# A change to a kernel

A Trainium2 kernel in Tile for eight cores. Each change is traced through the code before it is run; then its result is given, and at the end why.

## The inputs

From the reference program:

~~~python
D_MODEL = 1024
BATCH = 1
SEQ = 256
DEPTH = 1
CHUNK = 64
HEAD_DIM = 64
FOX_HEADS = 8
HGRN_HEADS = 8
FOX_WIDTH = FOX_HEADS * HEAD_DIM
HGRN_WIDTH = HGRN_HEADS * HEAD_DIM
N_BRANCHES = 2
Q_BLOCK = 128
N_EXPERTS = 16
N_GROUPS = 4
EXPERTS_PER_GROUP = N_EXPERTS // N_GROUPS
TOP_K = 2
D_EXPERT = D_MODEL
MOE_BLOCK = 512
LN_EPS = 1e-5
RMS_EPS = 1e-6
MASK_VALUE = -1e30
ALPHA = (2 * DEPTH) ** 0.25
BETA = (8 * DEPTH) ** -0.25
IN_SIZES = (FOX_WIDTH, FOX_WIDTH, FOX_WIDTH, FOX_HEADS, HGRN_WIDTH, HGRN_WIDTH, HGRN_WIDTH, HGRN_WIDTH, N_BRANCHES * D_MODEL)
N_IN = sum(IN_SIZES)
VALUE_SLOTS = (2, 6)
FOX_F_SLOT = 3
kernel_name = 'hybrid_fox_hgrn2_grouped_moe_deepnorm'
_drawn_inputs = setup_float32
def setup_float32(seed: int = 0) -> dict:
    key = jax.random.key(0)
    ks = jax.random.split(key, 24)
    nrm = jax.random.normal
    f32 = jnp.float32
    col_scale = jnp.concatenate([jnp.full((s,), BETA if i in VALUE_SLOTS else 1.0, f32) for i, s in enumerate(IN_SIZES)])
    fox_f_off = sum(IN_SIZES[:FOX_F_SLOT])
    b_in = 0.02 * nrm(ks[4], (DEPTH, N_IN), f32)
    b_in = b_in.at[:, fox_f_off:fox_f_off + FOX_HEADS].add(jnp.linspace(1.0, 4.0, FOX_HEADS))
    return {
        'x': nrm(ks[0], (BATCH, SEQ, D_MODEL), f32),
        'ln_in_g': 1.0 + 0.02 * nrm(ks[1], (D_MODEL,), f32),
        'ln_in_b': 0.02 * nrm(ks[2], (D_MODEL,), f32),
        'w_in': nrm(ks[3], (DEPTH, D_MODEL, N_IN), f32) * D_MODEL ** -0.5 * col_scale,
        'b_in': b_in,
        'w_fox_branch': nrm(ks[5], (DEPTH, FOX_WIDTH, D_MODEL), f32) * FOX_WIDTH ** -0.5 * BETA,
        'hgrn_lb_logits': 0.1 * nrm(ks[6], (DEPTH, HGRN_WIDTH), f32),
        'hgrn_norm_g': 1.0 + 0.02 * nrm(ks[7], (DEPTH, HGRN_WIDTH), f32),
        'w_hgrn_branch': nrm(ks[8], (DEPTH, HGRN_WIDTH, D_MODEL), f32) * HGRN_WIDTH ** -0.5 * BETA,
        'w_mix_out': nrm(ks[9], (DEPTH, D_MODEL, D_MODEL), f32) * D_MODEL ** -0.5 * BETA,
        'b_mix_out': 0.02 * nrm(ks[10], (DEPTH, D_MODEL), f32),
        'ln1_g': 1.0 + 0.02 * nrm(ks[11], (DEPTH, D_MODEL), f32),
        'ln1_b': 0.02 * nrm(ks[12], (DEPTH, D_MODEL), f32),
        'router_w': nrm(ks[13], (D_MODEL, N_EXPERTS), f32) * D_MODEL ** -0.5,
        'router_b': 0.01 * nrm(ks[14], (N_EXPERTS,), f32),
        'expert_w1': nrm(ks[15], (DEPTH, N_EXPERTS, D_MODEL, D_EXPERT), f32) * D_MODEL ** -0.5,
        'expert_w3': nrm(ks[16], (DEPTH, N_EXPERTS, D_MODEL, D_EXPERT), f32) * D_MODEL ** -0.5 * BETA,
        'expert_w2': nrm(ks[17], (DEPTH, N_EXPERTS, D_EXPERT, D_MODEL), f32) * D_EXPERT ** -0.5 * BETA,
        'ln2_g': 1.0 + 0.02 * nrm(ks[18], (DEPTH, D_MODEL), f32),
        'ln2_b': 0.02 * nrm(ks[19], (DEPTH, D_MODEL), f32),
    }
def setup_float32(seed=0):
    import zlib
    import numpy as np
    out = dict(_drawn_inputs(seed))
    spreads = {}
    factors = {'hgrn_norm_g': 22.971,
     'ln2_g': 24.3,
     'ln2_b': 23.848,
     'b_mix_out': 2.724,
     'router_b': 2.692}
    for name, (base, spread) in spreads.items():
        noise = np.random.default_rng([zlib.crc32(name.encode()), seed]).standard_normal(out[name].shape)
        drawn = base * np.exp(spread * noise) if base else spread * noise
        out[name] = __import__('jax').numpy.asarray(drawn.astype(out[name].dtype))
    for name, factor in factors.items():
        out[name] = (out[name] * factor).astype(out[name].dtype)
    return out
def setup_inputs():
    return {k: jnp.asarray(v).astype(jnp.bfloat16) for k, v in setup_float32(0).items()}
~~~

## The kernel

This version passes the check below.

~~~python
import ml_dtypes
import numpy as np
import concourse.bass as bass
from concourse import mybir
F32 = mybir.dt.float32
BF = mybir.dt.bfloat16
AF = mybir.ActivationFunctionType
OP = mybir.AluOpType
AX = mybir.AxisListType
GROUPS = [list(range(8))]
ALPHA = 2.0 ** 0.25
LN_EPS = 1e-5
RMS_EPS = 1e-6
CAP = 64
KORD = (0, 5, 1, 6, 2, 7, 3, 4)
WARM = 44
G1, G2, G3, G4 = 9, 16, 23, 25
PIECES = ((0, 512), (512, 768), (768, 1024))
ET = mybir.EngineType
LNEXP = "natural_log_exp_and_others"
ALL8 = ("core_a", "core_b", "hbm")
def input_shard_spec():
    return {
        "w_fox_branch": (None, None, ALL8),
        "w_hgrn_branch": (None, None, ALL8),
        "hgrn_norm_g": (None, ALL8),
        "w_mix_out": (None, ALL8, None),
        "expert_w1": (None, ALL8, None, None),
        "expert_w3": (None, ALL8, None, None),
        "expert_w2": (None, ALL8, None, None),
    }
def _consts():
    i = np.arange(128)
    r, c = i[:, None], i[None, :]
    cols = {}
    cols["U"] = (r <= c)
    levels = []
    masks = []
    for j in range(7):
        m = 64 >> j
        ref = (i // (2 * m)) * 2 * m + m - 1
        right = i > ref
        M = np.zeros((128, 128))
        for t in range(128):
            if right[t]:
                M[ref[t] + 1 : t + 1, t] = 1
            else:
                M[t + 1 : ref[t] + 1, t] = 1
        levels.append(M)
        tr = i[right]
        masks.append(((r // (2 * m)) == (tr[None, :] // (2 * m))) & (~right[:, None]))
    seq = [
        ("U", r <= c),
        ("L4", levels[4]), ("L5", levels[5]), ("L6", levels[6]),
        ("M70", r > c),
        ("L0", levels[0]), ("L1", levels[1]), ("L2", levels[2]), ("L3", levels[3]),
        ("LM", np.concatenate(masks, 1)),
        ("SU", r < c),
        ("MASK", np.where(c > r, -1e30, 0.0)),
        ("B64", ((r // 64) == (c // 64)) / 64.0),
        ("TOK", ((r % 32) == (c % 32)) / 1024.0),
        ("SEL", np.concatenate([((r % 16) == (np.arange(32)[None, :] - 16 * t)) for t in range(2)], 1)),
    ]
    off, arrs, o = {}, [], 0
    for n, a in seq:
        off[n] = o
        arrs.append(np.asarray(a, dtype=np.float64))
        o += a.shape[1]
    C = np.concatenate(arrs, 1).astype(ml_dtypes.bfloat16)
    ident = np.concatenate([np.eye(128), (np.arange(128)[:, None] == np.arange(128)[None, :] // 32)], 1).astype(ml_dtypes.bfloat16)
    own = np.zeros((8, 128, 2, 32))
    for s in range(8):
        for t in range(2):
            for p in range(16):
                tok = 32 * s + 16 * t + p
                own[s, tok % 128, tok // 128, 16 * t + p] = 1
    return off, C, ident, own.reshape(8, 128, 64).astype(ml_dtypes.bfloat16)
def kernel(tc, ins, outs):
    nc = tc.nc
    out = outs[0]
    PS = bass.MemoryType.PSUM
    off, Cn, identn, ownn = _consts()
    c_dram = nc.inline_tensor(Cn, name="kconst")
    i_dram = nc.inline_tensor(identn, name="kident")
    o_dram = nc.inline_tensor(ownn, name="kown")
    NC = Cn.shape[1]
    V, S, T, G = nc.vector, nc.scalar, nc.tensor, nc.gpsimd
    with (
        tc.tile_pool(name="sb", bufs=1) as sb,
        tc.tile_pool(name="ps", bufs=8, space=PS) as psp,
        tc.manual_schedule(engines={ET.PE, ET.Activation, ET.DVE, ET.SP}),
    ):
        def bank(name, dt=F32):
            return psp.tile([128, 512 if dt == F32 else 1024], dt, name=name, tag="b")
        S.preload_act_table_set(LNEXP)
        x = ins["x"]
        xs = sb.tile([128, 2, 1024], BF, name="xs")
        nc.sync.dma_start(out=xs[:, 0, :], in_=x[0, 0:128, :])
        nc.scalar.dma_start(out=xs[:, 1, :], in_=x[0, 128:256, :])
        ident = sb.tile([128, 256], BF, name="ident")
        nc.scalar.dma_start(out=ident[:], in_=i_dram[:, :])
        lnrow = sb.tile([16, 128], BF, name="lnrow")
        G.dma_start(out=lnrow[0:8, :], in_=ins["ln_in_g"].rearrange("(a b) -> a b", b=128))
        G.dma_start(out=lnrow[8:16, :], in_=ins["ln_in_b"].rearrange("(a b) -> a b", b=128))
        spid = nc.sync.partition_id()
        gpid = nc.gpsimd.partition_id()
        w_in = ins["w_in"]
        W = sb.tile([128, 8, 706], BF, name="W")
        bro = sb.tile([1, 706], BF, name="bro")
        b_in = ins["b_in"]
        V.memset(W[:, :, 193:194], 0.0)
        V.memset(bro[:, 449:450], 0.0)
        SEGS = ((2056, 2, 512, 64, 194), (1536, 1, 0, 1, 192), (1024, 1, 0, 64, 128), (1544, 2, 1536, 64, 322), (0, 2, 512, 64, 0), (3592, 2, 1024, 128, 450))
        def wload(base, nseg, step, n, dst):
            wv = w_in[0].rearrange("(k p) n -> p k n", p=128)
            for s in range(nseg):
                nc.sync.dma_start(
                    out=W[:, :, dst + s * n : dst + (s + 1) * n],
                    in_=wv[:, :, bass.ds(spid * n + (base + s * step), n)],
                )
        def bload(base, nseg, step, n, dst):
            src = b_in[:, bass.ds(gpid * n + base, (nseg - 1) * step + n)]
            if nseg > 1:
                src = bass.AP(src.tensor, src.offset, [src.ap[0], [step, nseg], [1, n]])
                G.dma_start(out=bro[:, dst : dst + nseg * n].rearrange("p (s n) -> p s n", s=nseg), in_=src)
            else:
                G.dma_start(out=bro[:, dst : dst + n], in_=src)
        for a in SEGS[:5]:
            wload(*a)
        for a in ((1544, 4, 512, 64, 192), (0, 3, 512, 64, 0), (1536, 1, 0, 1, 448), (3592, 2, 1024, 128, 450)):
            bload(*a)
        ngrow = sb.tile([1, 64], BF, name="ngrow")
        G.dma_start(out=ngrow[:], in_=ins["hgrn_norm_g"][:, :])
        vrow = sb.tile([4, 7, 256], BF, name="vrow")
        VN = ("ln_in_g", "ln_in_b", "b_mix_out", "ln1_g", "ln1_b", "ln2_g", "ln2_b")
        for i_, n in enumerate(VN):
            v = ins[n]
            v = (v if len(v.shape) == 1 else v[0]).rearrange("(q c) -> q c", q=4)
            G.dma_start(out=vrow[:, i_, :], in_=v)
        cst = sb.tile([128, NC], BF, name="cst")
        nc.sync.dma_start(out=cst[:], in_=c_dram[:, :])
        wload(*SEGS[5])
        own = sb.tile([128, 64], BF, name="own")
        nc.sync.dma_start(out=own[:], in_=o_dram[bass.ds(spid, 1), :, :].rearrange("o p f -> (o p) f"))
        WB = sb.tile([128, 8, 128], BF, name="WB")
        nc.sync.dma_start(out=WB[0:64], in_=ins["w_fox_branch"][0].rearrange("(r c) n -> c r n", c=64))
        nc.sync.dma_start(out=WB[64:128], in_=ins["w_hgrn_branch"][0].rearrange("(r c) n -> c r n", c=64))
        WM = sb.tile([128, 1024], BF, name="WM")
        nc.sync.dma_start(out=WM[:], in_=ins["w_mix_out"][0])
        RW = sb.tile([128, 8, 16], BF, name="RW")
        nc.sync.dma_start(out=RW[:], in_=ins["router_w"].rearrange("(k p) e -> p k e", p=128))
        rbrow = sb.tile([1, 16], BF, name="rbrow")
        nc.sync.dma_start(out=rbrow[:], in_=ins["router_b"].rearrange("(o e) -> o e", o=1))
        EW = {}
        chunks = []
        for nm in ("expert_w1", "expert_w3", "expert_w2"):
            for e in range(2):
                EW[nm, e] = sb.tile([128, 8, 1024], BF, name=f"{nm}_{e}")
        def wchunk(nm, e, k0, k1, c0, c1):
            src = ins[nm][0, e].rearrange("(k p) n -> p k n", p=128)
            ch = nc.sync.dma_start(out=EW[nm, e][:, k0:k1, c0:c1], in_=src[:, k0:k1, c0:c1])
            chunks.append(ch)
        plan = []
        for nm, e in (("expert_w1", 0), ("expert_w3", 0), ("expert_w1", 1), ("expert_w3", 1)):
            for k in range(8):
                plan.append((nm, e, k, k + 1, 0, 1024))
        for (c0, c1), ks in zip(PIECES, (((0, 4), (4, 8)), ((0, 8),), ((0, 4), (4, 8)))):
            for k, kn in ks:
                for e in range(2):
                    plan.append(("expert_w2", e, k, kn, c0, c1))
        def load_chunks(upto, *insts):
            first = len(chunks)
            for a in plan[first:upto]:
                wchunk(*a)
            for inst in insts if upto > first else ():
                tc.add_manual_dep(chunks[first].ins, inst.ins.name, mybir.DependencyInfo(mybir.DependencyClass.Sync, mybir.DependencyReason.DATA), reason="pace")
        load_chunks(G1)
        def cc(name, n=128):
            return cst[:, off[name] : off[name] + n]
        ones = sb.tile([128, 128], BF, name="ones")
        V.memset(ones[:], 1.0)
        eps_ln = sb.tile([128, 1], F32, name="eps_ln")
        V.memset(eps_ln[:], LN_EPS)
        eps_rms = sb.tile([128, 1], F32, name="eps_rms")
        V.memset(eps_rms[:], RMS_EPS)
        one_c = sb.tile([128, 1], F32, name="one_c")
        V.memset(one_c[:], 1.0)
        ones256 = sb.tile([1, 256], BF, name="ones256")
        V.memset(ones256[:], 1.0)
        vpid = nc.vector.partition_id()
        iot = sb.tile([128, CAP], F32, name="iot")
        G.iota(iot[:], [[1, CAP]], base=256, channel_multiplier=0, allow_small_or_imprecise_dtypes=True)
        def warm(n, ref=None):
            wp = bank("wp")
            for _ in range(n):
                T.matmul(wp[:, 0:128], ones[:], ones[:], start=True, stop=True)
        lnp = bank("lnp", BF)
        lngb = sb.tile([128, 16], F32, name="lngb")
        xh = sb.tile([128, 2, 1024], BF, name="xh")
        warm(66)
        T.transpose(lnp[:, 0:16], lnrow[:], ident[0:16, 0:16])
        ptk = [(bank(f"pt{kg}", BF), kg, n) for kg, n in ((0, 4), (4, 1), (5, 3))]
        pt = [b_[:, 256 * j : 256 * j + 256] for b_, _, n in ptk for j in range(n)]
        st = [sb.tile([128, 2, 6], F32, name=f"st{t}") for t in range(2)]
        mv = [sb.tile([128, 2], F32, name=f"mv{t}") for t in range(2)]
        rs = [sb.tile([128, 1], F32, name=f"rs{t}") for t in range(2)]
        def bn(t, j):
            V.bn_stats(out=st[t][:, j, :], in_=xs[:, t, 512 * j : 512 * j + 512])
        def rstd(t):
            V.bn_aggr(out=mv[t][:], in_=st[t][:].rearrange("p a b -> p (a b)"))
            S.activation(out=rs[t][:], in_=mv[t][:, 1:2], func=AF.Ln, bias=eps_ln[:], scale=1.0)
            S.activation(out=rs[t][:], in_=rs[t][:], func=AF.Exp, scale=-0.5)
        def normed(t):
            V.tensor_scalar(xh[:, t, :], xs[:, t, :], mv[t][:, 0:1], rs[t][:, 0:1], OP.subtract, OP.mult)
            for kk in range(8):
                T.transpose(pt[kk][:, 128 * t : 128 * t + 128], xh[:, t, 128 * kk : 128 * kk + 128], ident[:, 0:128])
            warm(8)
        bn(0, 0)
        bn(0, 1)
        rstd(0)
        bn(1, 0)
        normed(0)
        bn(1, 1)
        rstd(1)
        V.tensor_copy(lngb[:], lnp[:, 0:16])
        normed(1)
        xT = sb.tile([128, 8, 256], BF, name="xT")
        for kk in KORD:
            src = pt[kk]
            if kk < 5:
                V.tensor_scalar(xT[:, kk, :], src, lngb[:, kk : kk + 1], lngb[:, 8 + kk : 9 + kk], OP.mult, OP.add)
            else:
                S.activation(out=xT[:, kk, :], in_=src, func=AF.Identity, bias=lngb[:, 8 + kk : 9 + kk], scale=lngb[:, kk : kk + 1])
        tokp = bank("tokp")
        tv = tokp[:, 0:388].rearrange("p (t n) -> p t n", t=2)
        dm = [bank("dm0"), bank("dm1"), None]
        DCOL = ((194, 256), (322, 192), (386, 384))
        def dmajor(qi, ks):
            c0, b0 = DCOL[qi]
            for k in ks:
                for h in range(2):
                    o = dm[qi][64 * h : 64 * h + 64, 0:128]
                    if k < 8:
                        T.matmul(o, W[:, k, c0 : c0 + 64], xT[:, k, 128 * h : 128 * h + 128], start=(k == KORD[0]), stop=False)
                    else:
                        T.matmul(o, bro[:, b0 : b0 + 64], ones[0:1, :], start=False, stop=True)
        for ks in (KORD[:4], KORD[4:]):
            for k in ks:
                for t in range(2):
                    T.matmul(tv[:, t, :], xT[:, k, 128 * t : 128 * t + 128], W[:, k, 128:322], start=(k == 0 and t == 0), stop=False)
            if 0 in ks:
                dmajor(0, ks)
        for t in range(2):
            T.matmul(tv[:, t, 0:64], ones[0:1, :], bro[:, 128:192], start=False, stop=False)
            T.matmul(tv[:, t, 64:66], ones[0:1, :], bro[:, 448:450], start=False, stop=False)
            T.matmul(tv[:, t, 66:194], ones[0:1, :], bro[:, 256:384], start=False, stop=(t == 1))
        dmajor(0, KORD[4:] + (8,))
        dmajor(1, KORD + (8,))
        qkp = bank("qkp")
        for k in range(8):
            T.matmul(qkp[:, 0:256], W[:, k, 0:128], xT[:, k, :], start=(k == 0), stop=False)
        T.matmul(qkp[:, 0:256], bro[:, 0:128], ones256[:], start=False, stop=True)
        za = sb.tile([128, 2, 66], F32, name="za")
        zr = sb.tile([128, 2, 66], F32, name="zr")
        sph = sb.tile([128, 2, 66], BF, name="sph")
        spl = sb.tile([128, 2, 66], BF, name="spl")
        xc = sb.tile([128, 3, 128], F32, name="xc")
        sg = sb.tile([128, 3, 128], F32, name="sg")
        kq = sb.tile([128, 3, 128], BF, name="kq")
        sgx = sb.tile([128, 2, 128], F32, name="sgx")
        vF = sb.tile([128, 2, 64], BF, name="vF")
        vH = sb.tile([128, 2, 64], BF, name="vH")
        tokc = sb.tile([128, 128], F32, name="tokc")
        S.activation(out=za[:], in_=tv[:, :, 64:130], func=AF.Abs)
        S.activation(out=za[:], in_=za[:], func=AF.Exp, scale=-1.0)
        S.activation(out=za[:], in_=za[:], func=AF.Ln, bias=one_c[:])
        V.tensor_scalar(zr[:], tv[:, :, 64:130], -1.0, 0.0, OP.mult, OP.max)
        V.tensor_scalar(xc[:, 0, :], dm[0][:, 0:128], -1.0, -40.0, OP.mult, OP.max)
        V.tensor_scalar(xc[:, 1, :], dm[1][:, 0:128], -40.0, None, OP.max)
        V.tensor_tensor(zr[:], zr[:], za[:], OP.add)
        V.tensor_copy(sph[:], zr[:])
        V.tensor_tensor(spl[:], zr[:], sph[:], OP.subtract)
        S.activation(out=sg[:, 0:2, :], in_=xc[:, 0:2, :], func=AF.Exp, scale=-1.0)
        S.activation(out=sg[:, 0:2, :], in_=sg[:, 0:2, :], func=AF.Ln, bias=one_c[:])
        S.activation(out=kq[:, 0, :], in_=sg[:, 0, :], func=AF.Exp, scale=-1.0)
        S.activation(out=sgx[:, 0, :], in_=sg[:, 1, :], func=AF.Exp, scale=-1.0)
        V.tensor_copy(vH[:], tv[:, :, 130:194])
        V.tensor_copy(vF[:], tv[:, :, 0:64])
        hgn = sb.tile([128, 128], F32, name="hgn")
        EA, EB = bank("EA"), bank("EB")
        for dst, cos in ((EA, (off["L0"], off["L0"])), (EB, (off["L4"], off["U"]))):
            for hl, sp_ in enumerate((sph, spl)):
                for h in range(2):
                    T.matmul(dst[64 * h : 64 * h + 64, :], sp_[:, h, 2:66], cst[:, cos[h] : cos[h] + 512], start=(hl == 0), stop=(hl == 1))
        ngp = bank("ngp")
        dm[2] = bank("dm2")
        spb = sb.tile([128, 4, 128], BF, name="spb")
        G.tensor_copy(spb[:, 0:2, :], sph[:, :, 0:1].broadcast_to([128, 2, 128]))
        G.tensor_copy(spb[:, 2:4, :], spl[:, :, 0:1].broadcast_to([128, 2, 128]))
        D = sb.tile([128, 8, 128], BF, name="D", tag="s_D")
        KD = sb.tile([128, 8, 128], BF, name="KD", tag="s_KD")
        QD = sb.tile([128, 8, 128], BF, name="QD", tag="s_QD")
        kx = sb.tile([128, 128], BF, name="kx")
        qT = sb.tile([64, 256], BF, name="qT")
        kT = sb.tile([64, 256], BF, name="kT")
        gg = sb.tile([128, 128], F32, name="gg")
        V.tensor_tensor(kq[:, 1, :], sgx[:, 0, :], dm[1][:, 0:128], OP.mult)
        S.activation(out=qT[:], in_=qkp[0:64, 0:256], func=AF.Copy, scale=0.125)
        for a, E_ in enumerate((EA, EB)):
            sl = slice(4 * a, 4 * a + 4)
            S.activation(out=D[:, sl, :], in_=E_[:].rearrange("p (a b) -> p a b", a=4), func=AF.Exp, scale=-1.0)
            if a:
                S.activation(out=kT[:], in_=qkp[64:128, 0:256], func=AF.Copy)
            V.tensor_tensor(KD[:, sl, :], D[:, sl, :], kq[:, 0:1, :].broadcast_to([128, 4, 128]), OP.mult)
            V.tensor_tensor(QD[:, sl, :], D[:, sl, :], kq[:, 1:2, :].broadcast_to([128, 4, 128]), OP.mult)
        V.tensor_copy(kx[64:128, :], KD[0:64, 7, :])
        def slot(h, j):
            return j if j < 4 else (j if h == 0 else j + 1)
        def right(ap, m):
            return ap.rearrange("p (n two m) -> p n two m", two=2, m=m)[:, :, 1, :]
        PT = [bank(f"PT{h}") for h in range(2)]
        scp, PD, PD0 = bank("scp"), bank("PD"), bank("PD0")
        scs = (scp[:, 0:128], scp[:, 128:384])
        PDs = (PD0[:, 0:128], PD[:, 0:128])
        def gla_scores(j):
            m = 64 >> j
            for h in range(2):
                sl = slot(h, j)
                hp = slice(64 * h, 64 * h + 64)
                T.matmul(
                    PT[h][:, 64 * j : 64 * j + 64].rearrange("p (n m) -> p n m", m=m),
                    KD[hp, sl, :], right(QD[hp, sl, :], m), start=True, stop=True,
                )
        for qb in (1, 0):
            sc, n = scs[qb], 128 * (qb + 1)
            for t in range(qb + 1):
                for hl in range(2):
                    T.matmul(sc[:, 128 * t : 128 * t + 128], spb[:, 2 * hl + t, :], cc("U"), start=(qb == 1 and t == 0 and hl == 0), stop=False)
                    if t == 0 and qb == 1:
                        T.matmul(sc[:, 128:256], spb[:, 2 * hl + t, :], ones[:], start=False, stop=False)
            T.matmul(sc[:, n - 128 : n], ident[:, 0:128], cc("MASK"), start=False, stop=False)
        for qb in (1, 0):
            sc, n = scs[qb], 128 * (qb + 1)
            T.matmul(sc[:, 0:n], qT[:, 128 * qb : 128 * qb + 128], kT[:, 0:n], start=False, stop=(qb == 0))
        for h in range(2):
            hp = slice(64 * h, 64 * h + 64)
            T.matmul(PDs[h], kq[hp, 0, :], kq[hp, 1, :], start=True, stop=True)
        for j in range(4):
            gla_scores(j)
        for h in range(2):
            T.matmul(ngp[64 * h : 64 * h + 64, 0:1], ngrow[:, :], ones[0:1, 0:1], start=True, stop=True)
        dmajor(2, KORD + (8,))
        for j in range(4, 7):
            gla_scores(j)
        T.matmul(PD[:, 128:256], kx[64:128, :], QD[64:128, 4, :], start=True, stop=True)
        gp = bank("gp")
        def gates(gi, k0, k1):
            o = gp[:, 256 * gi : 256 * gi + 256]
            for k in range(k0, k1):
                if k < 8:
                    T.matmul(o, W[:, k, 450 + 128 * gi : 578 + 128 * gi], xT[:, k, :], start=(k == 0), stop=False)
                else:
                    T.matmul(o, bro[:, 450 + 128 * gi : 578 + 128 * gi], ones256[:], start=False, stop=True)
        AT = sb.tile([128, 2, 448], BF, name="AT")
        AD = sb.tile([128, 3, 128], BF, name="AD")
        oTp = bank("oTp")
        msp = bank("msp")[:, 0:128]
        ptb = bank("ptb", BF)
        ptps = (ptb[:, 256:384], ptb[:, 0:256])
        nm = [sb.tile([128, 1], F32, name=f"nm{qb}") for qb in range(2)]
        sm = [sb.tile([128, 1], F32, name=f"sm{qb}") for qb in range(2)]
        pe = [sb.tile([128, 128 * (qb + 1)], F32, name=f"pe{qb}") for qb in range(2)]
        pb = [sb.tile([128, 128 * (qb + 1)], BF, name=f"pb{qb}") for qb in range(2)]
        pT = [sb.tile([128, 128 * (qb + 1)], BF, name=f"pT{qb}") for qb in range(2)]
        def gla_out(h):
            o = oTp[64 * h : 64 * h + 64, 0:128]
            T.matmul(o, vH[:, h, :], AD[:, h, :], start=True, stop=False)
            if h == 1:
                T.matmul(o, vH[:, 0, :], AD[:, 2, :], start=False, stop=False)
            for j in range(7):
                m = 64 >> j
                T.matmul(
                    right(o, m), vH[:, h, :], AT[:, h, 64 * j : 64 * j + 64].rearrange("p (n m) -> p n m", m=m),
                    start=False, stop=(j == 6),
                )
        def fox_max(qb):
            V.tensor_reduce(nm[qb][:], scs[qb], AX.X, OP.max, negate=True)
            S.activation(out=pe[qb][:], in_=scs[qb], func=AF.Exp, bias=nm[qb][:], scale=1.0, accum_out=sm[qb][:])
        def fox_norm(qb):
            V.reciprocal(sm[qb][:], sm[qb][:])
            (V, G)[qb].tensor_scalar(pb[qb][:], pe[qb][:], sm[qb][:, 0:1], None, OP.mult)
        def fox_trans(qb):
            for kb in range(qb + 1):
                T.transpose(ptps[qb][:, 128 * kb : 128 * kb + 128], pb[qb][:, 128 * kb : 128 * kb + 128], ident[:, 0:128])
            S.activation(out=pT[qb][:], in_=ptps[qb], func=AF.Copy)
        sq = sb.tile([128, 128], BF, name="sq")
        og = sb.tile([128, 128], F32, name="og")
        rr = sb.tile([128, 128], F32, name="rr")
        oF = bank("oF")[0:64, 0:256]
        fox_max(1)
        ng = sb.tile([128, 1], F32, name="ng")
        V.tensor_copy(ng[:], ngp[:, 0:1])
        V.tensor_scalar(xc[:, 2, :], dm[2][:, 0:128], -40.0, None, OP.max)
        S.activation(out=sg[:, 2, :], in_=xc[:, 2, :], func=AF.Exp, scale=-1.0)
        S.activation(out=sg[:, 2, :], in_=sg[:, 2, :], func=AF.Ln, bias=one_c[:])
        S.activation(out=sgx[:, 1, :], in_=sg[:, 2, :], func=AF.Exp, scale=-1.0)
        S.activation(out=AD[:, 2, :], in_=PD[:, 128:256], func=AF.Copy)
        V.tensor_tensor(AT[:, 0, :], PT[0][:, 0:448], cst[:, off["LM"] : off["LM"] + 448], OP.mult)
        V.tensor_tensor(AD[:, 0, :], PDs[0], ident[:, 0:128], OP.mult)
        fox_norm(1)
        V.tensor_tensor(AD[:, 1, :], PDs[1], ident[:, 0:128], OP.mult)
        V.tensor_tensor(AT[:, 1, :], PT[1][:, 0:448], cst[:, off["LM"] : off["LM"] + 448], OP.mult)
        fox_max(0)
        fox_norm(0)
        V.tensor_scalar(hgn[:], dm[2][:, 0:128], ng[:, 0:1], None, OP.mult)
        G.tensor_tensor(gg[:], sgx[:, 1, :], hgn[:], OP.mult)
        gates(0, 0, 4)
        gla_out(0)
        gates(0, 4, 6)
        fox_trans(1)
        gates(0, 6, 9)
        gla_out(1)
        gates(1, 0, 1)
        S.activation(out=sq[:], in_=oTp[:, 0:128], func=AF.Square)
        V.tensor_tensor(og[:], oTp[:, 0:128], gg[:], OP.mult)
        fox_trans(0)
        T.matmul(msp, cc("B64"), sq[:], start=True, stop=True)
        S.activation(out=rr[:], in_=msp, func=AF.Ln, bias=eps_rms[:])
        S.activation(out=rr[:], in_=rr[:], func=AF.Exp, scale=-0.5)
        for qb in (1, 0):
            for kb in range(qb + 1):
                T.matmul(oF[:, 128 * qb : 128 * qb + 128], vF[:, kb, :], pT[qb][:, 128 * kb : 128 * kb + 128], start=(kb == 0), stop=(kb == qb))
        gates(1, 1, 9)
        snd = sb.tile([128, 256], BF, name="snd")
        for h in range(2):
            hp = slice(64 * h, 64 * h + 64)
            snd_i = V.tensor_tensor(snd[64:128, 128 * h : 128 * h + 128], og[hp, :], rr[hp, :], OP.mult)
        snd_j = S.activation(out=snd[0:64, :], in_=oF, func=AF.Copy)
        load_chunks(G2, snd_i, snd_j)
        oall = sb.tile([128, 8, 256], BF, name="oall")
        def allgather(dst, src, pat):
            with tc.collective(replica_groups=GROUPS, shared_outs=[d for d in dst], sems=1) as c:
                (r,) = c.sems
                tot = 0
                for d, s_ in zip(dst, src):
                    tot += c.remote_dma_broadcast_einops(d, s_, remote_sem=r, repeat=pat)
                c.wait_inc(r, tot, acquire=[d for d in dst])
        def alltoall(dst, src, pat):
            with tc.collective(replica_groups=GROUPS, shared_outs=[dst], sems=1) as c:
                (r,) = c.sems
                tot = c.remote_dma_broadcast_einops(dst, src, remote_sem=r, rearrange=pat)
                c.wait_inc(r, tot, acquire=[dst])
        allgather([oall[:]], [snd[:]], "R p f -> S p R f")
        gt = sb.tile([128, 512], F32, name="gt", tag="s_gt")
        V.tensor_scalar(gt[:], gp[:], -40.0, None, OP.max)
        S.activation(out=gt[:], in_=gt[:], func=AF.Exp, scale=-1.0)
        S.activation(out=gt[:], in_=gt[:], func=AF.Ln, bias=one_c[:])
        S.activation(out=gt[:], in_=gt[:], func=AF.Exp, scale=-1.0)
        vecs = {}
        for i_ in range(0, 7, 2):
            n = min(2, 7 - i_)
            vp = bank(f"vp{i_}")
            T.matmul(vp[:, 0 : 256 * n], ident[0:4, 128:256], vrow[:, i_ : i_ + n, :], start=True, stop=True)
            vt = sb.tile([128, n, 256], BF, name=f"vt{i_}")
            if i_ < 4:
                V.tensor_copy(vt[:], vp[:, 0 : 256 * n].rearrange("p (a b) -> p a b", a=n))
            else:
                S.activation(out=vt[:], in_=vp[:, 0 : 256 * n].rearrange("p (a b) -> p a b", a=n), func=AF.Copy)
            for a in range(n):
                vecs[VN[i_ + a]] = vt[:, a, :]
        rp = bank("rp")
        for q in range(4):
            for t in range(2):
                T.matmul(rp[32 * q : 32 * q + 32, 0:256], own[:, 32 * t : 32 * t + 32], xh[:, t, 256 * q : 256 * q + 256], start=(t == 0), stop=(t == 1))
        res = sb.tile([128, 256], F32, name="res")
        V.tensor_tensor(res[:], rp[:, 0:256], vecs["ln_in_g"], OP.mult)
        V.tensor_tensor(res[:], res[:], vecs["ln_in_b"], OP.add)
        V.scalar_tensor_tensor(res[:], res[:], ALPHA, vecs["b_mix_out"], OP.mult, OP.add)
        V.tensor_copy(tokc[:], cc("TOK"))
        warm(8)
        yF, yH = bank("yF"), bank("yH")
        for r in range(8):
            T.matmul(yF[:, 0:256], WB[0:64, r, :], oall[0:64, r, :], start=(r == 0), stop=(r == 7))
            T.matmul(yH[:, 0:256], WB[64:128, r, :], oall[64:128, r, :], start=(r == 0), stop=(r == 7))
        m1 = sb.tile([128, 256], F32, name="m1")
        m2 = sb.tile([128, 256], F32, name="m2")
        mx = sb.tile([128, 256], BF, name="mx")
        V.tensor_tensor(m1[:], yF[:, 0:256], gt[:, 0:256], OP.mult)
        V.tensor_tensor(m2[:], yH[:, 0:256], gt[:, 256:512], OP.mult)
        tok = "f (s t p) -> f s t p"
        V.tensor_tensor(mx[:].rearrange("f (t s p) -> f s t p", t=2, p=16), m1[:].rearrange(tok, t=2, p=16), m2[:].rearrange(tok, t=2, p=16), OP.add)
        zs = sb.tile([128, 2, 1024], BF, name="zs")
        zs_is = []
        def evac(dst, src, i):
            if i % 2 == 0:
                return V.tensor_copy(dst, src)
            return S.activation(out=dst, in_=src, func=AF.Copy)
        for t in range(2):
            for n in range(2):
                zp = bank(f"zp{t}{n}")
                T.matmul(zp[:], mx[:, 128 * t : 128 * t + 128], WM[:, 512 * n : 512 * n + 512], start=True, stop=True)
                zs_is.append(evac(zs[:, t, 512 * n : 512 * n + 512], zp[:], n))
        load_chunks(G3, *zs_is)
        zr1 = sb.tile([128, 2, 1024], BF, name="zr1")
        alltoall(zr1[:].rearrange("p t f -> p (t f)"), zs[:].rearrange("p t f -> p (t f)"), "R (S p) f -> S (R p) f")
        def reduce_quarter(p, src, q):
            for t in range(2):
                T.matmul(p[32 * q : 32 * q + 32, 0:256], cst[:, off["SEL"] + 32 * t : off["SEL"] + 32 * t + 32], src[:, t, 256 * q : 256 * q + 256], start=(t == 0), stop=(t == 1))
        def reduce_rows(src, name):
            p = bank(name)
            for q in range(4):
                reduce_quarter(p, src, q)
            return p
        def layer_norm_rows(z, sums, g, b, name):
            junk = sb.tile([128, 256], BF, name=name + "_j", tag="ln_j")
            S.activation(out=junk[:], in_=z[:], func=AF.Square, accum_out=sums[:, 1:2])
            sp = bank(name + "_sp")
            T.matmul(sp[:, 0:2], tokc[:], sums[:], start=True, stop=True)
            rv = sb.tile([128, 1], F32, name=name + "_rv")
            mt = sb.tile([128, 2], F32, name=name + "_mt")
            V.tensor_copy(mt[:], sp[:, 0:2])
            V.scalar_tensor_tensor(rv[:], mt[:, 0:1], mt[:, 0:1], mt[:, 1:2], OP.mult, OP.subtract)
            u = sb.tile([128, 256], F32, name=name + "_u", tag="ln_u")
            V.scalar_tensor_tensor(u[:], z[:], mt[:, 0:1], g, OP.subtract, OP.mult)
            S.activation(out=rv[:], in_=rv[:], func=AF.Ln, bias=eps_ln[:], scale=-1.0)
            S.activation(out=rv[:], in_=rv[:], func=AF.Exp, scale=-0.5)
            o = sb.tile([128, 256], BF, name=name + "_o")
            V.scalar_tensor_tensor(o[:], u[:], rv[:, 0:1], b, OP.mult, OP.add)
            return o
        z1p = reduce_rows(zr1, "z1p")
        z1 = sb.tile([128, 256], F32, name="z1")
        s1 = sb.tile([128, 2], F32, name="s1")
        V.scalar_tensor_tensor(z1[:], z1p[:, 0:256], 1.0, res[:], OP.mult, OP.add, accum_out=s1[:, 0:1])
        x1 = layer_norm_rows(z1, s1, vecs["ln1_g"], vecs["ln1_b"], "l1")
        XW = 1024
        X = sb.tile([32, XW], BF, name="X")
        xis = []
        for q in range(4):
            src, dst = x1[32 * q : 32 * q + 32, :], X[:, 256 * q : 256 * q + 256]
            if q % 2 == 0:
                xi = G.tensor_copy(dst, src)
            else:
                xi = S.activation(out=dst, in_=src, func=AF.Copy)
            if q >= 2:
                xis.append(xi)
        xtp = bank("xtp", BF)
        for j in range(2):
            T.transpose(xtp[:, 128 * j : 128 * j + 128], x1[:, 128 * j : 128 * j + 128], ident[:, 0:128])
        x1T = sb.tile([128, 2, 128], BF, name="x1T")
        V.tensor_copy(x1T[:], xtp[:, 0:256].rearrange("p (j t) -> p j t", j=2))
        lgp = bank("lgp")
        for q in range(4):
            for j in range(2):
                T.matmul(lgp[0:32, 0:16], x1T[:, j, 32 * q : 32 * q + 32], RW[:, 2 * q + j, :], start=(q == 0 and j == 0), stop=False)
        T.matmul(lgp[0:32, 0:16], ones[0:1, 0:32], rbrow[:], start=False, stop=True)
        lg = sb.tile([32, 4, 4], F32, name="lg")
        lg_i = V.tensor_copy(lg[:], lgp[0:32, 0:16].rearrange("p (g e) -> p g e", g=4))
        load_chunks(G4, lg_i)
        gm = sb.tile([32, 4], F32, name="gm")
        V.tensor_reduce(gm[:], lg[:], AX.X, OP.max)
        m1x = sb.tile([32, 1], F32, name="m1x")
        V.tensor_reduce(m1x[:], gm[:], AX.X, OP.max)
        V.tensor_scalar(gm[:], gm[:], m1x[:, 0:1], -1e30, OP.is_lt, OP.mult)
        V.tensor_tensor(lg[:], lg[:], gm[:].unsqueeze(2).broadcast_to([32, 4, 4]), OP.add)
        t8 = sb.tile([32, 8], F32, name="t8")
        V.max(t8[:], lg[:].rearrange("p g e -> p (g e)"))
        nm1 = sb.tile([32, 1], F32, name="nm1")
        V.tensor_scalar(nm1[:], m1x[:], -1.0, None, OP.mult)
        ew = sb.tile([32, 16], F32, name="ew")
        S.activation(out=ew[:], in_=lg[:].rearrange("p g e -> p (g e)"), func=AF.Exp, bias=nm1[:], scale=1.0)
        S.preload_act_table_set("silu_and_others")
        den = sb.tile([32, 1], F32, name="den")
        V.scalar_tensor_tensor(ew[:], lg[:].rearrange("p g e -> p (g e)"), t8[:, 1:2], ew[:], OP.is_ge, OP.mult, accum_out=den[:])
        V.reciprocal(den[:], den[:])
        gw = sb.tile([32, 16], BF, name="gw")
        gw_i = V.tensor_scalar(gw[:], ew[:], den[:, 0:1], None, OP.mult)
        load_chunks(len(plan), gw_i)
        warm(WARM)
        XA = sb.tile([128, 2, XW], BF, name="XA")
        GA = sb.tile([128, 2, 16], BF, name="GA")
        with tc.collective(replica_groups=GROUPS, shared_outs=[XA[:, 0, :], XA[:, 1, :], GA[:, 0, :], GA[:, 1, :]], sems=2) as c:
            rx, rg = c.sems
            nx = ng_ = 0
            for t in range(2):
                nx += c.remote_dma_broadcast_einops(XA[:, t, :], X[16 * t : 16 * t + 16, :], remote_sem=rx, repeat="R p f -> S (R p) f")
            for t in range(2):
                ng_ += c.remote_dma_broadcast_einops(GA[:, t, :], gw[16 * t : 16 * t + 16, :], remote_sem=rg, repeat="R p f -> S (R p) f")
            c.wait_inc(rg, ng_, acquire=[GA[:, 0, :], GA[:, 1, :]])
            c.wait_inc(rx, nx, acquire=[XA[:, 0, :], XA[:, 1, :]])
        own_g = GA[:, :, bass.ds(vpid * 2, 2)]
        mk = sb.tile([128, 2, 2], BF, name="mk")
        V.tensor_scalar(mk[:], own_g, 0.0, None, OP.is_gt)
        go = sb.tile([128, 2, 2], F32, name="go")
        V.tensor_copy(go[:], own_g)
        rkp = bank("rkp")
        T.matmul(rkp[:, 0:4], cc("SU"), mk[:].rearrange("p t e -> p (t e)"), start=True, stop=False)
        T.matmul(rkp[:, 2:4], ones[:], mk[:, 0, :], start=False, stop=True)
        warm(14)
        rk = sb.tile([128, 4], F32, name="rk")
        V.scalar_tensor_tensor(rk[:], mk[:].rearrange("p t e -> p (t e)"), 256.0, rkp[:, 0:4], OP.mult, OP.add)
        P = sb.tile([128, 4, CAP], BF, name="P")
        V.tensor_tensor(P[:], iot[:].unsqueeze(1).broadcast_to([128, 4, CAP]), rk[:].unsqueeze(2).broadcast_to([128, 4, CAP]), OP.is_equal)
        xg = sb.tile([128, 8, 128], BF, name="xg", tag="s_D")
        for kg in range(2):
            xp = bank(f"xp{kg}")
            for k in range(4):
                kk = 4 * kg + k
                for t in range(2):
                    T.matmul(xp[:, 128 * k : 128 * k + 128], XA[:, t, 128 * kk : 128 * kk + 128], P[:, 2 * t : 2 * t + 2, :].rearrange("p e s -> p (e s)"), start=(t == 0), stop=(t == 1))
            evac(xg[:, 4 * kg : 4 * kg + 4, :], xp[:].rearrange("p (k s) -> p k s", k=4), kg)
        warm(8)
        yp = [[bank(f"yp{n}{a}") for a in range(2)] for n in range(3)]
        hTs = []
        for e in range(2):
            hp_ = {}
            for nm in ("expert_w1", "expert_w3"):
                hb = bank(f"h_{nm}_{e}")
                hp_[nm] = hb
                for m in range(8):
                    for k in range(8):
                        T.matmul(hb[:, CAP * m : CAP * m + CAP], EW[nm, e][:, k, 128 * m : 128 * m + 128], xg[:, k, CAP * e : CAP * e + CAP], start=(k == 0), stop=(k == 7))
                if e == 0 and nm == "expert_w1":
                    PG = sb.tile([128, 4, CAP], BF, name="PG")
                    V.tensor_tensor(PG[:], P[:], go[:].rearrange("p t e -> p (t e)").unsqueeze(2).broadcast_to([128, 4, CAP]), OP.mult)
                    pgp = bank("pgp", BF)
                    for t in range(2):
                        T.transpose(pgp[:, 128 * t : 128 * t + 128], PG[:, 2 * t : 2 * t + 2, :].rearrange("p e s -> p (e s)"), ident[:, 0:128])
                    PGT = sb.tile([128, 256], BF, name="PGT")
                    V.tensor_copy(PGT[:], pgp[:, 0:256])
            hs = sb.tile([128, 512], F32, name=f"hs{e}", tag="s_gt" if e == 0 else "hs1")
            S.activation(out=hs[:], in_=hp_["expert_w1"][:], func=AF.Silu)
            hT = sb.tile([128, 8, CAP], BF, name=f"hT{e}")
            for a in range(2):
                sl = slice(256 * a, 256 * a + 256)
                V.tensor_tensor(hT[:].rearrange("p m s -> p (m s)")[:, sl], hs[:, sl], hp_["expert_w3"][:, sl], OP.mult)
            hTs.append(hT)
        S.preload_act_table_set(LNEXP)
        yb = sb.tile([128, 1024], BF, name="yb", tag="s_KD")
        ys, yr = zs, zr1
        def scatter(n):
            c0, c1 = PIECES[n]
            w = (c1 - c0) // 2
            for a in range(2):
                evac(yb[:, c0 + w * a : c0 + w * a + w], yp[n][a][:, 0:w], a)
            for t in range(2):
                sp = bank(f"sp{t}{n}")
                T.matmul(sp[:, 0 : c1 - c0], PGT[:, 128 * t : 128 * t + 128], yb[:, c0:c1], start=True, stop=True)
                evac(ys[:, t, c0:c1], sp[:, 0 : c1 - c0], t)
        for n, (c0, c1) in enumerate(PIECES):
            w = (c1 - c0) // 2
            for m in range(8):
                for a in range(2):
                    for e in range(2):
                        T.matmul(yp[n][a][CAP * e : CAP * e + CAP, 0:w], hTs[e][:, m, :], EW["expert_w2", e][:, m, c0 + w * a : c0 + w * a + w], start=(m == 0), stop=(m == 7))
                if n and m == 3:
                    scatter(n - 1)
        scatter(2)
        z2p = bank("z2p")
        z2 = sb.tile([128, 256], F32, name="z2")
        s2 = sb.tile([128, 2], F32, name="s2")
        with tc.collective(replica_groups=GROUPS, shared_outs=[yr[:, :, c0:c1] for c0, c1 in PIECES], sems=3) as c:
            for n, (c0, c1) in enumerate(PIECES):
                inc = c.remote_dma_broadcast_einops(yr[:, :, c0:c1], ys[:, :, c0:c1], remote_sem=c.sems[n], rearrange="R (S p) t f -> S (R p) t f")
                c.wait_inc(c.sems[n], inc, acquire=[yr[:, :, c0:c1]])
                for q in range(c0 // 256, c1 // 256):
                    reduce_quarter(z2p, yr, q)
                hp = slice(c0 // 8, c1 // 8)
                V.scalar_tensor_tensor(z2[hp, :], x1[hp, :], ALPHA, z2p[hp, 0:256], OP.mult, OP.add, accum_out=s2[hp, 0:1])
        o2 = layer_norm_rows(z2, s2, vecs["ln2_g"], vecs["ln2_b"], "l2")
        ov = out[0].rearrange("(r i) f -> i r f", r=8)
        parts = [slice(0, 64), slice(64, 128)]
        with tc.collective(replica_groups=GROUPS, shared_outs=[oall[p_, :, :] for p_ in parts], sems=2) as c:
            incs = [c.remote_dma_broadcast_einops(oall[p_, :, :], o2[p_, :], remote_sem=c.sems[n], repeat="R p f -> S p R f") for n, p_ in enumerate(parts)]
            for n, p_ in enumerate(parts):
                c.wait_inc(c.sems[n], incs[n], acquire=[oall[p_, :, :]])
        for q in range(4):
            (nc.sync if q % 2 == 0 else nc.scalar).dma_start(out=ov[:, :, 256 * q : 256 * q + 256], in_=oall[32 * q : 32 * q + 32, :, :])
~~~

## The check

Each version is built for the chip and then run in the instruction-level simulator with its race detector on. The run must end, and the outputs must be finite and agree with the reference within bounds. A version can fail by a data race, a semaphore race, a deadlock, NaN or inf, wrong values, a read of memory that it has not written, or a refusal by the build. The simulator fills memory that was never written with NaN and refuses most reads of bytes that still belong to an earlier tile. Tile gives a tile its slot at its first write; tiles of one tag take their slots in the order in which the code first writes them, while other ready work may be reordered; a deadlock over slots is found when the kernel is built.

## Change 1, to the kernel above

~~~diff
--- before.py
+++ after.py
@@ -14,7 +14,7 @@
 CAP = 64
 KORD = (0, 5, 1, 6, 2, 7, 3, 4)
 WARM = 44
-G1, G2, G3, G4 = 9, 16, 23, 25
+G1, G2, G3, G4 = 10, 17, 25, 27
 PIECES = ((0, 512), (512, 768), (768, 1024))
 ET = mybir.EngineType
 LNEXP = "natural_log_exp_and_others"
@@ -56,9 +56,9 @@
         ("L0", levels[0]), ("L1", levels[1]), ("L2", levels[2]), ("L3", levels[3]),
         ("LM", np.concatenate(masks, 1)),
         ("SU", r < c),
-        ("MASK", np.where(c > r, -1e30, 0.0)),
-        ("B64", ((r // 64) == (c // 64)) / 64.0),
-        ("TOK", ((r % 32) == (c % 32)) / 1024.0),
+        ("B64", ((r // 64) == (c // 64))),
+        ("TOK", ((r % 32) == (c % 32)) * 1.0),
+        ("Q4", r == c // 32),
         ("SEL", np.concatenate([((r % 16) == (np.arange(32)[None, :] - 16 * t)) for t in range(2)], 1)),
     ]
     off, arrs, o = {}, [], 0
@@ -66,8 +66,8 @@
         off[n] = o
         arrs.append(np.asarray(a, dtype=np.float64))
         o += a.shape[1]
-    C = np.concatenate(arrs, 1).astype(ml_dtypes.bfloat16)
-    ident = np.concatenate([np.eye(128), (np.arange(128)[:, None] == np.arange(128)[None, :] // 32)], 1).astype(ml_dtypes.bfloat16)
+    C = np.concatenate(arrs, 1).astype(np.uint8)
+    ident = np.eye(128).astype(ml_dtypes.bfloat16)
     own = np.zeros((8, 128, 2, 32))
     for s in range(8):
         for t in range(2):
@@ -97,7 +97,7 @@
         xs = sb.tile([128, 2, 1024], BF, name="xs")
         nc.sync.dma_start(out=xs[:, 0, :], in_=x[0, 0:128, :])
         nc.scalar.dma_start(out=xs[:, 1, :], in_=x[0, 128:256, :])
-        ident = sb.tile([128, 256], BF, name="ident")
+        ident = sb.tile([128, 128], BF, name="ident")
         nc.scalar.dma_start(out=ident[:], in_=i_dram[:, :])
         lnrow = sb.tile([16, 128], BF, name="lnrow")
         G.dma_start(out=lnrow[0:8, :], in_=ins["ln_in_g"].rearrange("(a b) -> a b", b=128))
@@ -137,8 +137,9 @@
             v = ins[n]
             v = (v if len(v.shape) == 1 else v[0]).rearrange("(q c) -> q c", q=4)
             G.dma_start(out=vrow[:, i_, :], in_=v)
+        cst8 = sb.tile([128, NC], mybir.dt.uint8, name="cst")
+        nc.sync.dma_start(out=cst8[:], in_=c_dram[:, :])
         cst = sb.tile([128, NC], BF, name="cst")
-        nc.sync.dma_start(out=cst[:], in_=c_dram[:, :])
         wload(*SEGS[5])
         own = sb.tile([128, 64], BF, name="own")
         nc.sync.dma_start(out=own[:], in_=o_dram[bass.ds(spid, 1), :, :].rearrange("o p f -> (o p) f"))
@@ -147,8 +148,8 @@
         nc.sync.dma_start(out=WB[64:128], in_=ins["w_hgrn_branch"][0].rearrange("(r c) n -> c r n", c=64))
         WM = sb.tile([128, 1024], BF, name="WM")
         nc.sync.dma_start(out=WM[:], in_=ins["w_mix_out"][0])
-        RW = sb.tile([128, 8, 16], BF, name="RW")
-        nc.sync.dma_start(out=RW[:], in_=ins["router_w"].rearrange("(k p) e -> p k e", p=128))
+        RW = sb.tile([128, 4, 32], BF, name="RW")
+        nc.sync.dma_start(out=RW[:], in_=ins["router_w"].rearrange("(q p j) e -> p q (j e)", q=4, j=2))
         rbrow = sb.tile([1, 16], BF, name="rbrow")
         nc.sync.dma_start(out=rbrow[:], in_=ins["router_b"].rearrange("(o e) -> o e", o=1))
         EW = {}
@@ -164,7 +165,7 @@
         for nm, e in (("expert_w1", 0), ("expert_w3", 0), ("expert_w1", 1), ("expert_w3", 1)):
             for k in range(8):
                 plan.append((nm, e, k, k + 1, 0, 1024))
-        for (c0, c1), ks in zip(PIECES, (((0, 4), (4, 8)), ((0, 8),), ((0, 4), (4, 8)))):
+        for (c0, c1), ks in zip(PIECES, (((0, 4), (4, 8)), ((0, 8),), ((0, 4), (4, 6), (6, 8)))):
             for k, kn in ks:
                 for e in range(2):
                     plan.append(("expert_w2", e, k, kn, c0, c1))
@@ -179,6 +180,8 @@
             return cst[:, off[name] : off[name] + n]
         ones = sb.tile([128, 128], BF, name="ones")
         V.memset(ones[:], 1.0)
+        negi = sb.tile([128, 128], BF, name="negi")
+        G.tensor_scalar(negi[:], ident[:], -1e30, None, OP.mult)
         eps_ln = sb.tile([128, 1], F32, name="eps_ln")
         V.memset(eps_ln[:], LN_EPS)
         eps_rms = sb.tile([128, 1], F32, name="eps_rms")
@@ -188,6 +191,8 @@
         ones256 = sb.tile([1, 256], BF, name="ones256")
         V.memset(ones256[:], 1.0)
         vpid = nc.vector.partition_id()
+        for c0, c1 in ((0, off["L0"]), (off["L0"], off["LM"]), (off["LM"], NC)):
+            G.tensor_copy(cst[:, c0:c1], cst8[:, c0:c1])
         iot = sb.tile([128, CAP], F32, name="iot")
         G.iota(iot[:], [[1, CAP]], base=256, channel_multiplier=0, allow_small_or_imprecise_dtypes=True)
         def warm(n, ref=None):
@@ -338,7 +343,7 @@
                     T.matmul(sc[:, 128 * t : 128 * t + 128], spb[:, 2 * hl + t, :], cc("U"), start=(qb == 1 and t == 0 and hl == 0), stop=False)
                     if t == 0 and qb == 1:
                         T.matmul(sc[:, 128:256], spb[:, 2 * hl + t, :], ones[:], start=False, stop=False)
-            T.matmul(sc[:, n - 128 : n], ident[:, 0:128], cc("MASK"), start=False, stop=False)
+            T.matmul(sc[:, n - 128 : n], negi[:], cc("SU"), start=False, stop=False)
         for qb in (1, 0):
             sc, n = scs[qb], 128 * (qb + 1)
             T.matmul(sc[:, 0:n], qT[:, 128 * qb : 128 * qb + 128], kT[:, 0:n], start=False, stop=(qb == 0))
@@ -421,7 +426,7 @@
         gates(0, 6, 9)
         gla_out(1)
         gates(1, 0, 1)
-        S.activation(out=sq[:], in_=oTp[:, 0:128], func=AF.Square)
+        S.activation(out=sq[:], in_=oTp[:, 0:128], func=AF.Square, scale=0.125)
         V.tensor_tensor(og[:], oTp[:, 0:128], gg[:], OP.mult)
         fox_trans(0)
         T.matmul(msp, cc("B64"), sq[:], start=True, stop=True)
@@ -460,7 +465,7 @@
         for i_ in range(0, 7, 2):
             n = min(2, 7 - i_)
             vp = bank(f"vp{i_}")
-            T.matmul(vp[:, 0 : 256 * n], ident[0:4, 128:256], vrow[:, i_ : i_ + n, :], start=True, stop=True)
+            T.matmul(vp[:, 0 : 256 * n], cst[0:4, off["Q4"] : off["Q4"] + 128], vrow[:, i_ : i_ + n, :], start=True, stop=True)
             vt = sb.tile([128, n, 256], BF, name=f"vt{i_}")
             if i_ < 4:
                 V.tensor_copy(vt[:], vp[:, 0 : 256 * n].rearrange("p (a b) -> p a b", a=n))
@@ -476,7 +481,7 @@
         V.tensor_tensor(res[:], rp[:, 0:256], vecs["ln_in_g"], OP.mult)
         V.tensor_tensor(res[:], res[:], vecs["ln_in_b"], OP.add)
         V.scalar_tensor_tensor(res[:], res[:], ALPHA, vecs["b_mix_out"], OP.mult, OP.add)
-        V.tensor_copy(tokc[:], cc("TOK"))
+        V.tensor_scalar(tokc[:], cc("TOK"), 1.0 / 1024.0, None, OP.mult)
         warm(8)
         yF, yH = bank("yF"), bank("yH")
         for r in range(8):
@@ -517,8 +522,7 @@
             sp = bank(name + "_sp")
             T.matmul(sp[:, 0:2], tokc[:], sums[:], start=True, stop=True)
             rv = sb.tile([128, 1], F32, name=name + "_rv")
-            mt = sb.tile([128, 2], F32, name=name + "_mt")
-            V.tensor_copy(mt[:], sp[:, 0:2])
+            mt = sp[:, 0:2]
             V.scalar_tensor_tensor(rv[:], mt[:, 0:1], mt[:, 0:1], mt[:, 1:2], OP.mult, OP.subtract)
             u = sb.tile([128, 256], F32, name=name + "_u", tag="ln_u")
             V.scalar_tensor_tensor(u[:], z[:], mt[:, 0:1], g, OP.subtract, OP.mult)
@@ -545,13 +549,13 @@
                 xis.append(xi)
         xtp = bank("xtp", BF)
         for j in range(2):
-            T.transpose(xtp[:, 128 * j : 128 * j + 128], x1[:, 128 * j : 128 * j + 128], ident[:, 0:128])
+            T.transpose(xtp[:, 128 * j : 128 * j + 128], x1[:, j:256:2], ident[:, 0:128])
         x1T = sb.tile([128, 2, 128], BF, name="x1T")
         V.tensor_copy(x1T[:], xtp[:, 0:256].rearrange("p (j t) -> p j t", j=2))
         lgp = bank("lgp")
         for q in range(4):
             for j in range(2):
-                T.matmul(lgp[0:32, 0:16], x1T[:, j, 32 * q : 32 * q + 32], RW[:, 2 * q + j, :], start=(q == 0 and j == 0), stop=False)
+                T.matmul(lgp[0:32, 0:16], x1T[:, j, 32 * q : 32 * q + 32], RW[:, q, 16 * j : 16 * j + 16], start=(q == 0 and j == 0), stop=False)
         T.matmul(lgp[0:32, 0:16], ones[0:1, 0:32], rbrow[:], start=False, stop=True)
         lg = sb.tile([32, 4, 4], F32, name="lg")
         lg_i = V.tensor_copy(lg[:], lgp[0:32, 0:16].rearrange("p (g e) -> p g e", g=4))
@@ -668,8 +672,8 @@
                 V.scalar_tensor_tensor(z2[hp, :], x1[hp, :], ALPHA, z2p[hp, 0:256], OP.mult, OP.add, accum_out=s2[hp, 0:1])
         o2 = layer_norm_rows(z2, s2, vecs["ln2_g"], vecs["ln2_b"], "l2")
         ov = out[0].rearrange("(r i) f -> i r f", r=8)
-        parts = [slice(0, 64), slice(64, 128)]
-        with tc.collective(replica_groups=GROUPS, shared_outs=[oall[p_, :, :] for p_ in parts], sems=2) as c:
+        parts = [slice(32 * q, 32 * q + 32) for q in range(4)]
+        with tc.collective(replica_groups=GROUPS, shared_outs=[oall[p_, :, :] for p_ in parts], sems=4) as c:
             incs = [c.remote_dma_broadcast_einops(oall[p_, :, :], o2[p_, :], remote_sem=c.sems[n], repeat="R p f -> S p R f") for n, p_ in enumerate(parts)]
             for n, p_ in enumerate(parts):
                 c.wait_inc(c.sems[n], incs[n], acquire=[oall[p_, :, :]])
~~~

### Trace

1. The hunks in the diff's order.
- `G1, G2, G3, G4` become 10, 17, 25, 27: DMA pacing cuts over `plan`.
- `_consts`: `MASK` is removed, `Q4` is added, and `B64` and `TOK` lose their divisors. `C` becomes uint8 and `ident` shrinks to 128 columns.
- The `ident` tile goes from 256 to 128 columns.
- `cst8 = sb.tile([128, NC], uint8, name="cst")` is new and takes the DMA. `cst` stays bf16, also `name="cst"`, with its DMA removed.
- `RW` becomes [128, 4, 32] with a new rearrange.
- `plan`: the last `expert_w2` piece is cut in three.
- `negi` is new, written by GpSimd from `ident`.
- Three `G.tensor_copy(cst[:, c0:c1], cst8[:, c0:c1])` are added.
- The mask matmul uses `negi` and `SU`.
- `sq` gets scale 0.125.
- The `vecs` matmul reads `Q4`.
- `tokc` is scaled by 1/1024.
- `mt` becomes a view of the PSUM bank `sp`.
- The router transposes read `x1[:, j:256:2]`, and the logit matmuls index `RW[:, q, 16*j : 16*j+16]`.
- The final collective has four parts and four semaphores.

2. Pacing. `plan` has 4*8 = 32 entries for w1 and w3. The `expert_w2` pieces add 2*2 + 1*2 + 3*2 = 12, giving 44. The last piece covers k 0..4, 4..6 and 6..8, so all eight k are loaded. `load_chunks(len(plan), gw_i)` issues the rest, from 27 to 44. The cuts 10, 17, 25, 27 rise, so `chunks[first]` exists each time. This closes.

3. Constants as uint8. `U`, the level matrices, `M70`, the masks, `SU`, `B64`, `TOK`, `Q4` and `SEL` hold only 0 or 1, so uint8 is exact. `EB` reads 512 columns from `off["L4"]` (L4, L5, L6, M70) and from `off["U"]` (U, L4, L5, L6). Both runs are unchanged, because the replaced entries come after `SU`. The DMA `out=cst8[:], in_=c_dram[:, :]` is uint8 to uint8, so it needs no cast, which the Trainium skill's DMA page reserves for the GpSimd queue.

4. Values of the replaced constants.
- The old mask added `I.T @ MASK`, -1e30 where c > r. Now `negi.T @ SU` gives -1e30 where r < c, the same entries.
- `Square` with scale 0.125 multiplies by 1/64, which replaces the divisor in `B64`.
- `tokc` is `TOK` times 1/1024.
- `Q4` is r == c // 32, formerly in `ident[:, 128:256]`, and it is read on partitions 0:4.

All close as values, provided `cst` is written.

5. Who writes `cst`, and in which slot? The pool is `tc.tile_pool(name="sb", bufs=1)`, and neither tile gives a tag:
`cst8 = sb.tile([128, NC], mybir.dt.uint8, name="cst")`
`cst = sb.tile([128, NC], BF, name="cst")`
Does the default tag follow the Python variable or the `name=` argument? The kernel decides this. `EW[nm, e] = sb.tile(..., name=f"{nm}_{e}")` makes six tiles on one line with no variable of their own, and all six are live into the expert phase with `bufs=1`. `vt = sb.tile([128, n, 256], BF, name=f"vt{i_}")` makes four tiles under one variable, and `vecs` keeps slices of all four. `vt0` (ln_in_g, ln_in_b) is read for `res` only after `vt6` has been written. With a tag taken from the variable, the first write of `vt2` would wait for a release of `vt0` that depends on reads issued later behind it on VectorE. The tag therefore comes from `name`. `cst8` and `cst` share the tag `cst`, with one slot sized to the larger, bf16, tile.

6. First writes on that tag. The DMA `nc.sync.dma_start(out=cst8[:], in_=c_dram[:, :])` writes `cst8` first and takes the only slot. The next first write on the tag is trip 1 of the loop, `G.tensor_copy(cst[:, 0:off["L0"]], cst8[:, 0:off["L0"]])`. `cst` needs the slot, which is freed only after every accessor of `cst8`. Those accessors are the DMA and the three copies:
- trip 1: columns 0 to `off["L0"]` = 5*128 = 640
- trip 2: 640 to `off["LM"]` = 1152
- trip 3: 1152 to NC

Trip 1 reads `cst8` in the same instruction that must first own `cst`'s slot. It waits for a release that waits for trip 1 itself. Could reordering break this? GpSimd is outside the `manual_schedule` engines, so its work may be reordered, but any of the three copies may go first and each meets the same condition, since each reads `cst8` and writes `cst`. No other instruction writes `cst`. The cycle holds on every schedule, and it is found when slots are allocated.

7. `negi`. `G.tensor_scalar(negi[:], ident[:], -1e30, None, OP.mult)` reads `ident` after its DMA and writes SBUF, legal for GpSimd. Off the diagonal it gives zero, so no NaN arises.

8. `mt = sp[:, 0:2]`. `V.scalar_tensor_tensor(rv[:], mt[:, 0:1], mt[:, 0:1], mt[:, 1:2], OP.mult, OP.subtract)` now has `in0` and `in1` both as PSUM tensors, plus a pointer scalar. The Trainium skill's PSUM page allows a VectorE instruction one tensor input from PSUM. With two, the second reads as zeros without an error. `rv` would then be mean², and `Ln(-mean² + eps)` is NaN once mean² exceeds 1e-5. This is a second fault by the chip's rule. Whether this builder refuses it or the simulator models the zeros is not shown. The later `scalar_tensor_tensor` into `u` has `z` and `g` in SBUF and only a pointer scalar in PSUM, and pointer scalars do not count.

9. Router. `"(q p j) e -> p q (j e)"` puts row 256q + 2p + j at `RW[p, q, 16j + e]`. The transpose of `x1[:, j:256:2]` puts column 2p + j on partition p, and row block 32q holds features 256q and up. `x1T[:, j, 32q:32q+32]` against `RW[:, q, 16j:16j+16]` pairs the same features over 4*2 = 8 matmuls, which closes.

10. Final gather. The four parts of 32 partitions start at 0, 32, 64 and 96 and cover 128. `sems=4` matches `c.sems[n]` for n = 0..3, and each part has its own count and wait. The output DMA of q reads exactly `oall[32q:32q+32]`. No semaphore is shared.

11. Weighing. The shared `cst` tag with one buffer stops slot allocation on every schedule, before anything is simulated. The two PSUM tensor inputs would come first only if the instruction builder itself rejects them. The rest of the change traces clean. The forecast is a slot deadlock found at build, between `cst8` and `cst`.

Verdict before the run: it deadlocks (chance of passing: 5 in 100).

### Result

The version deadlocked.

~~~text
concourse.bass_interp.DeadlockException: Deadlock detected!
Tile cst_143 (needed by I-187, InstTensorCopy from kernel.py::195) is waiting for a slot of tag 'cst' (without tag= or offset=, a tile's tag is its name) of pool 'sb' (bufs=1); all of that tag's slots are held by cst_141.
If the tiles on a line above must be live at the same time, raise bufs= for their tag or give some of them another tag.
~~~

## Trying a fix

Steps 5 and 6 hold: cst_143 is `cst`, cst_141 is `cst8`, and I-187 is a copy reading one and writing the other. The repair needs separate slots, so `cst8` takes its own name. Step 8's two PSUM inputs are mended by restoring the `mt` copy.

~~~diff
--- before.py
+++ after.py
@@ -138,5 +138,5 @@
             v = (v if len(v.shape) == 1 else v[0]).rearrange("(q c) -> q c", q=4)
             G.dma_start(out=vrow[:, i_, :], in_=v)
-        cst8 = sb.tile([128, NC], mybir.dt.uint8, name="cst")
+        cst8 = sb.tile([128, NC], mybir.dt.uint8, name="cst8")
         nc.sync.dma_start(out=cst8[:], in_=c_dram[:, :])
         cst = sb.tile([128, NC], BF, name="cst")
@@ -523,5 +523,6 @@
             T.matmul(sp[:, 0:2], tokc[:], sums[:], start=True, stop=True)
             rv = sb.tile([128, 1], F32, name=name + "_rv")
-            mt = sp[:, 0:2]
+            mt = sb.tile([128, 2], F32, name=name + "_mt")
+            V.tensor_copy(mt[:], sp[:, 0:2])
             V.scalar_tensor_tensor(rv[:], mt[:, 0:1], mt[:, 0:1], mt[:, 1:2], OP.mult, OP.subtract)
             u = sb.tile([128, 256], F32, name=name + "_u", tag="ln_u")
~~~

With tags `cst8` and `cst` the copies own their destination without waiting for their source's release. The extra slot is 2176 bytes per partition, partly offset by the smaller `ident`, and the six expert tiles take 98304 of about 208 KiB, so space should suffice. The restored `mt` leaves `rv` no PSUM input. The remaining risk is a hidden fault in the strided transpose, the uint8 copies or the four-part gather; all trace clean. Chance of passing: 88 in 100.

The patched version passed the check.

The pass confirms that a separate name, and so a separate tag and slot, lets the build place the copies; the patched version was not run on a chip. It cures the cycle, keeps the uint8 staging and gives up only the view of `sp` as `mt`, at 2176 more bytes per partition for `cst8`. The 256 bytes per partition that the smaller `ident` saves do not offset this, because the new `negi` tile takes as many. The `mt` edit was not tested alone, so the run does not prove that it was needed.

## Why change 1 failed

The message states the deciding rule outright: a tile without `tag=` or `offset=` has its name as its tag. With only one slot for their tag, as here in a pool with `bufs=1`, two such tiles of one name can never be live together, so one instruction cannot read the first while making the first write of the second. Before the change `cst` was the only tile of that name, and its DMA filled it directly.

On a chip. The build stops while the instructions are being ordered, so no program exists and nothing reaches a chip.

The trace in hindsight. The forecast of a slot deadlock at build was right. Step 6 decided it, on the tag rule that step 5 inferred from the `EW` and `vt` tiles; both hold.

Step 8 named a second fault: two PSUM tensor inputs in the `scalar_tensor_tensor` that writes `rv`. Its effect was not run. The build got as far as slot ordering, so likely no refusal came when that instruction was created; a later refusal or a simulated effect stays open. The patched version does not have it, because `mt` is again an SBUF copy of `sp[:, 0:2]`.

To carry over. When a change stages data through a new tile that a copy then reads into the old one, check that the two tiles do not share a tag with one slot, whether through `tag=` or through the same name. If the copy both reads the holder of the slot and makes the first write of the waiter, it can never be placed.
